# A change to a kernel

A Trainium2 kernel in raw Bass. Each change is traced through the code before it is run; then its result is given, and at the end why.

## The inputs

From the reference program:

~~~python
D_MODEL = 1024
BATCH = 1
SEQ = 512
DEPTH = 2
CHUNK = 64
Q_BLOCK = 128
EPS = 1e-6
ROPE_THETA = 10000.0
CONV_DIM = D_MODEL
CONV_W = 3
SSD_HEADS = 16
SSD_HEAD_DIM = 64
SSD_DIM = SSD_HEADS * SSD_HEAD_DIM
SSD_GROUPS = 2
SSD_STATE = 64
SSD_CONV_W = 4
SSD_CONV_DIM = SSD_DIM + 2 * SSD_GROUPS * SSD_STATE
IN_EVEN = 3 * CONV_DIM + SSD_DIM + SSD_CONV_DIM + SSD_HEADS
MIX_EVEN = CONV_DIM + SSD_DIM
DIFF_HEADS = 8
DIFF_HEAD_DIM = 64
D_FF = 2816
N_EXPERTS = 8
TOP_K = 2
MOE_BLOCK = 128
N_EVEN = (DEPTH + 1) // 2
N_ODD = DEPTH // 2
kernel_name = "hybrid_conv_ssd_diffattn_moe_trunk"
~~~

The reference program's inputs, by name, type and shape:

~~~text
x: float32 [1, 512, 1024]
even_norm_mix: float32 [1, 1024]
even_w_in: float32 [1, 1024, 5392]
even_conv_w: float32 [1, 3, 1024]
ssd_conv_w: float32 [1, 4, 1280]
ssd_conv_b: float32 [1, 1280]
ssd_dt_bias: float32 [1, 16]
ssd_a_log: float32 [1, 16]
ssd_d: float32 [1, 16]
ssd_norm_g: float32 [1, 1024]
even_w_out: float32 [1, 2048, 1024]
even_norm_ffn: float32 [1, 1024]
ffn_w_gate: float32 [1, 1024, 2816]
ffn_w_up: float32 [1, 1024, 2816]
ffn_w_down: float32 [1, 2816, 1024]
odd_norm_mix: float32 [1, 1024]
attn_w_qkv: float32 [1, 1024, 3072]
attn_q_norm: float32 [1, 64]
attn_k_norm: float32 [1, 64]
attn_lambda_q1: float32 [1, 64]
attn_lambda_k1: float32 [1, 64]
attn_lambda_q2: float32 [1, 64]
attn_lambda_k2: float32 [1, 64]
attn_sub_norm: float32 [1, 128]
attn_w_o: float32 [1, 1024, 1024]
odd_norm_ffn: float32 [1, 1024]
moe_w_router: float32 [1, 1024, 8]
moe_w_gate: float32 [1, 8, 1024, 2816]
moe_w_up: float32 [1, 8, 1024, 2816]
moe_w_down: float32 [1, 8, 2816, 1024]
~~~

## The kernel

This version passes the check below. Parts that the changes do not touch are left out, as marked.

~~~python
import math
import numpy as np
import concourse.bass as bass
from concourse import mybir
F32 = mybir.dt.float32
F32R = mybir.dt.float32r
I32 = mybir.dt.int32
U32 = mybir.dt.uint32
ALU = mybir.AluOpType
ACT = mybir.ActivationFunctionType
AX = mybir.AxisListType
P = 128
D = 1024
SEQ = 512
NT = SEQ // P
KD = D // P
EPS = 1e-6
SSD_HEADS, SSD_HD, SSD_N = 16, 64, 64
GROUP_HEADS = SSD_HEADS // 2
XBC_TILES = (D + 4 * SSD_N) // P
COL_CG, COL_HV, COL_Z, COL_XBC = D, 2 * D, 3 * D, 4 * D
COL_END = 4 * D + XBC_TILES * P + SSD_HEADS
HEADS, HD = 16, 64
# ... lines 24 to 30 stand in the diff
HALF_UNITS = (HALF_FT + 1) // 2
E = 8
CAP = 160
FREE = 132
SMALL = 3
WIDE = E - SMALL
WIDTHS = (CAP,) + (FREE,) * (WIDE - 1) + (P,) * SMALL
EXTRA = 7
MAXPASS = E + EXTRA
ROUNDS = FT // 2
WSLOTS = 4
S_CHUNKS = 6
# ... lines 43 to 49 left out
AHEAD = 3
# ... lines 51 to 58 left out
U_QKV = U_FF + 2 * FF_HALF
U_WO = U_QKV + 24
N_UNITS = U_WO + 8
# ... lines 62 to 67 left out
def build_trunk(nc, t, y_dram, h_slots):
    base = (nc.sbuf_base + 63) // 64 * 64
    top = nc.sbuf_usable_end
    def place(name, shape, dtype, offset):
        n = int(np.prod(shape[1:])) * 4
        assert base + offset + n <= top, (name, base + offset + n - top)
        return nc.alloc_sbuf_tensor_at(name, shape, dtype, offset=base + offset), offset + n
    x_sb, o = place("x_sb", [P, NT, D], F32, 0)
    act_a_hi, o = place("act_a_hi", [P, KD, SEQ], F32R, o)
    act_a_lo, o_b = place("act_a_lo", [P, KD, SEQ], F32R, o)
    act_b_hi, o = place("act_b_hi", [P, KD, SEQ], F32R, o_b)
    act_b_lo, o = place("act_b_lo", [P, KD, SEQ], F32R, o)
# ... lines 80 to 83 left out
    htmp, o = place("htmp", [P, D], F32, o)
    ident, o = place("ident", [P, P], F32, o)
# ... lines 86 to 90 left out
    stat, o = place("stat", [P, 64], F32, o)
    scratch = o
    xbcT, o = place("xbcT", [P, XBC_TILES, SEQ], F32, scratch)
# ... lines 94 to 106 left out
    conv_acc, cg_sb = htmp[:, 0:SEQ], htmp[:, SEQ:2 * SEQ]
    o_xs = scratch + XBC_TILES * SEQ * 4 + NT * D * 4
    xbc_in, o2 = place("xbc_in", [P, 2, 516], F32, o_xs)
    xbc_acc, o2 = place("xbc_acc", [P, 2, SEQ], F32, o2)
    dt_rows, o2 = place("dt_rows", [P, SEQ], F32, o2)
    rows_sb, o2 = place("rows_sb", [P, P], F32, o2)
    htmp2, o2 = place("htmp2", [P, D], F32, scratch + XBC_TILES * SEQ * 4)
    htmp3, o2 = place("htmp3", [P, D], F32, scratch + 65536 - D * 4)
    normed = {0: (htmp, htmp2), 2: (htmp, htmp3), 3: (htmp, htmp3)}
    ff_hi, o = place("ff_hi", [P, HALF_FT, SEQ], F32R, scratch)
    ff_lo, o = place("ff_lo", [P, HALF_FT, SEQ], F32R, o)
    ff_gate, o = place("ff_gate", [P, 2, SEQ], F32, o)
    ff_val, o = place("ff_val", [P, 2, SEQ], F32, o)
    q_tok, o = place("q_tok", [P, NT, D], F32, scratch)
    k_tok, o = place("k_tok", [P, NT, D], F32, o)
    v_tok, o = place("v_tok", [P, NT, D], F32, o)
    trig, o = place("trig", [P, NT, 2, 32], F32, o)
    rot_c, o = place("rot_c", [P, 2, NT, HD], F32, o)
    rot_s, o = place("rot_s", [P, 2, NT, HD], F32, o)
    att_small, o = place("att_small", [P, 8 * HD], F32, o)
    head_ss, o = place("head_ss", [P, 64], F32, o)
    rot_tmp, o = place("rot_tmp", [P, SEQ], F32, o_b)
    rot_sum, o = place("rot_sum", [P, SEQ], F32, o)
    sq_tmp, o = place("sq_tmp", [P, SEQ], F32, o)
    qT, o = place("qT", [P, KD, SEQ], F32, SEQ * NT * 4 * 2)
    kT, o = place("kT", [P, KD, SEQ], F32, o)
# ... lines 133 to 139 stand in the diff
    sq_dump, _ = place("sq_dump", [P, D], F32, scratch)
    ps = nc.alloc_psum_tensor("ps", [P, 8, 512], F32)
    def tile_of(n, j):
        return NT - 1 - j if n == 4 else j
    def flat(ap):
        return ap.bitcast(F32)
    sems = {}
    def sem(name):
        sems[name] = nc.alloc_semaphore(name)
        return sems[name]
    unit_in = [sem(f"unit_in{i}") for i in range(RAW_SLOTS)]
    hi_done, lo_done, unit_used = sem("hi_done"), sem("lo_done"), sem("unit_used")
# ... lines 152 to 162 left out
    z_evac = sem("z_evac")
    cg_evac, cghv_ready, bg_used, ya_hi, ya_lo = (sem("cg_evac"), sem("cghv_ready"), sem("bg_used"),
                                                  sem("ya_hi"), sem("ya_lo"))
    xs_turned, ssd_small, seg_done = sem("xs_turned"), sem("ssd_small"), sem("seg_done")
    xs_evac, es_ready, seg_exp = sem("xs_evac"), sem("es_ready"), sem("seg_exp")
    dtri_ready, xdt_ready, xw_ready = sem("dtri_ready"), sem("xdt_ready"), sem("xw_ready")
    mix_ready, ssd_out, state_ready = sem("mix_ready"), sem("ssd_out"), sem("state_ready")
    dx_ready, y_evac, y_sq, y_rms = sem("dx_ready"), sem("y_evac"), sem("y_sq"), sem("y_rms")
    acc_evac, v_evac, v_rest = sem("acc_evac"), sem("v_evac"), sem("v_rest")
    ff_silu, ff_mul, ff_hi_done, ff_lo_done = sem("ff_silu"), sem("ff_mul"), sem("ff_hi_done"), sem("ff_lo_done")
    lam_exp, qk_sq, qk_rms, qk_ready = sem("lam_exp"), sem("qk_sq"), sem("qk_rms"), sem("qk_ready")
    qk_root = sem("qk_root")
# ... lines 175 to 182 stand in the diff
    def feature_unit(w, c):
        return w[:, c:c + P].rearrange("(k p) n -> p k n", p=P), (KD, P)
    def token_unit(w, k0, c, n=2):
        return w[k0 * P:(k0 + n) * P, c:c + 512].rearrange("(k p) n -> p k n", p=P), (n, 512)
    w_in, w_out = t["even_w_in"][0], t["even_w_out"][0]
    w_gate, w_up, w_down = t["ffn_w_gate"][0], t["ffn_w_up"][0], t["ffn_w_down"][0]
    w_qkv, w_o = t["attn_w_qkv"][0], t["attn_w_o"][0]
    units = [feature_unit(w_in, COL_XBC + P * f) for f in range(XBC_TILES)]
    units += [feature_unit(w_in, COL_END - P)]
    units += [token_unit(w_in, 2 * k, COL_Z + 512 * g) for g in range(2) for k in range(4)]
    units += [feature_unit(w_in, c + P * a) for a in range(KD) for c in (COL_CG, COL_HV, 0)]
    units += [token_unit(w_out, 2 * k, 512 * g) for g in range(2) for k in range(8)]
# ... lines 195 to 206 left out
    for s, at in enumerate((scratch, scratch + 24576, NT * D * 4 + 24576, NT * D * 4)):
        wg, o = place(f"w_gate{s}", [P, KD, 2 * P], F32, at)
# ... lines 209 to 214 left out
    w_router, o = place("w_router", [P, KD, E], F32, scratch + 57344)
# ... lines 216 to 219 left out
    assert o <= scratch + 65536
    moe_ss = rt[:, 0:16]
    iota_e, iota_w = rt[:, 272:280], rt[:, 280:296]
    def load_expert_round(sp, e, r, s):
        wg, wu, wd = w_slots[s]
        c = slice(2 * P * r, 2 * P * (r + 1))
# ... lines 226 to 228 left out
    def turn_h(pe, tt):
        pe.wait_ge(h_made, tt + 1)
        for half in range(2):
# ... lines 232 to 234 left out
            for j in range(4):
                c = (4 * half + j) * P
                mm = pe.transpose(ps[:, 4 + i % 4, j * P:(j + 1) * P], h_tok[:, tt, c:c + P], ident[:])
# ... lines 238 to 241 left out
    def _(sp):
# ... lines 243 to 264 left out
        for u in range(N_UNITS):
# ... lines 266 to 281 left out
            if u == U_FF + 2 * FF_HALF - 6:
                sp.wait_ge(ff_lo_done, FT)
                sp.dma_start(trig[:], t["rope"].rearrange("(t p) a c -> p t a c", p=P)).then_inc(att_in, 16)
                for i, name in enumerate(("attn_q_norm", "attn_k_norm", "attn_lambda_q1", "attn_lambda_k1",
                                          "attn_lambda_q2", "attn_lambda_k2")):
                    sp.dma_start(att_small[:, HD * i:HD * i + HD],
# ... lines 288 to 292 left out
    def _(pe):
# ... lines 294 to 351 left out
        def turn(n, tt, source):
            pe.wait_ge(h_ready, NT * n + tt + 1)
            for half in range(2):
# ... lines 355 to 358 left out
                for j in range(4):
                    c = (4 * half + j) * P
                    mm = pe.transpose(ps[:, bank, j * P:(j + 1) * P], source(tile_of(n, tt))[:, c:c + P], ident[:])
# ... lines 362 to 366 left out
        def first_features(n, u0, bank_free=None):
            for half in range(2):
                turned_parts(n, 2 * half + 1)
                cut = slice(256 * half, 256 * half + 256)
# ... lines 371 to 438 left out
        pe.transpose(ps[:, 0, 0:N_ROWS], rows_sb[0:N_ROWS, :], ident[0:N_ROWS, 0:N_ROWS]).then_inc(rows_turned, 1)
# ... lines 440 to 447 left out
        for tt in range(NT):
            mm = pe.transpose(ps[:, 5, tt * P:(tt + 1) * P], dt_rows[:, tt * P:(tt + 1) * P], ident[:])
# ... lines 450 to 454 left out
        def ssd_first(c):
            ts = slice(c * P, (c + 1) * P)
# ... lines 457 to 463 left out
            for f in range(KD):
                pe.transpose(ps[:, 4 + f // 4, (f % 4) * P:(f % 4 + 1) * P], xbcT[:, f, ts], ident[:])
            pe.transpose(ps[:, 3, 0:P], xbcT[:, KD, ts], ident[:]).then_inc(xs_turned, 1)
# ... lines 467 to 470 left out
            for g in range(2):
                r = slice(64 * g, 64 * g + 64)
# ... lines 473 to 484 left out
        def ssd_second(c):
            ts = slice(c * P, (c + 1) * P)
# ... lines 487 to 494 left out
            if c >= 1:
                for g in range(2):
                    r = slice(64 * g, 64 * g + 64)
                    mm = pe.matmul(ps[:, 6 + g, :], xbcT[r, KD + 1, ts], state[r, :], start=True, stop=True)
            if c < NT - 1:
                pe.wait_ge(es_ready, c + 1)
                for g in range(2):
                    r = slice(64 * g, 64 * g + 64)
# ... lines 503 to 566 left out
        for i, source in enumerate((q_tok, k_tok)):
            for pair in range(PAIRS):
                n = 8 * i + pair
                if n >= 4:
                    pe.wait_ge(qk_evac[n % 2], n // 2 - 1)
                for tt in range(NT):
                    mm = pe.transpose(ps[:, n % 4, tt * P:(tt + 1) * P],
                                      source[:, tt, pair * P:(pair + 1) * P], ident[:])
                mm.then_inc(qk_turned, 1)
        pe.wait_ge(qk_evac[0], 8)
        pe.wait_ge(qk_evac[1], 8)
        pe.wait_ge(v_evac, 6)
        pe.wait_ge(v_rest, 2)
        def heads_tile(tt):
# ... lines 581 to 592 stand in the diff
                    pe.matmul(ps[:, b, 0:w], qT[r, pair, i * P:(i + 1) * P], kT[r, pair, 0:w],
                              start=True, stop=False, skip_group_check=True)
# ... lines 595 to 616 stand in the diff
        pe.wait_ge(heads_evac, N)
        def turn_h_two():
            pe.wait_ge(acc_evac, 44)
            turn_h(pe, 0)
            turn_h(pe, 1)
        token_out_last(G_WO + 1, U_WO + 4, KD, of(act_b_hi, act_b_lo), turn_h_two)
    @block.scalar
    def _(act):
        made = [0]
        def high_parts(upto):
            while made[0] <= min(upto, N_UNITS - 1):
                u = made[0]
# ... lines 629 to 631 left out
                act.activation(w_hi[:, u % HL_SLOTS, 0:size(u)], raw[:, u % RAW_SLOTS, 0:size(u)],
                               ACT.Copy).then_inc(hi_done, 1)
                made[0] += 1
        def after(u):
            high_parts(u + AHEAD)
            act.wait_ge(unit_used, u + 1)
        def root_mean_square(k, tt, dump):
            act.drain()
            act.activation(dump, x_sb[:, tt, :], ACT.Square, accum_out=stat[:, 8 * k + tt:8 * k + tt + 1])
            act.drain()
            act.activation(stat[:, 8 * k + 4 + tt:8 * k + 5 + tt], stat[:, 8 * k + tt:8 * k + tt + 1], ACT.Sqrt,
                           scale=1.0 / D, bias=stat[:, 60:61]).then_inc(rms_done, 1)
        def turned_high(n, hi, u0, scale=1.0, last_two=None):
            for tt in range(NT):
                if n == 0:
                    high_parts(tt)
                elif tt == 1:
                    high_parts(u0 + AHEAD)
                if last_two and tt == 2:
                    last_two()
                for half in range(2):
                    i = 8 * n + 2 * tt + half
                    act.wait_ge(turned, i + 1)
                    act.activation(hi[:, 4 * half:4 * half + 4, tile_of(n, tt) * P:(tile_of(n, tt) + 1) * P],
                                   ps[:, TURN_BANK[n] + (2 * tt + half) % 4, :].rearrange("p (a b) -> p a b", a=4),
                                   ACT.Copy, scale=scale).then_inc(hi_ev, 1)
        def load_root_table():
            act.activation(stat[:, 62:63], stat[:, 60:61], ACT.Sqrt)
# ... lines 660 to 666 left out
        def norm_by_tile(k, n, u0, tile_ready):
# ... lines 668 to 670 left out
            def high(tt):
                for half in range(2):
                    i = 8 * n + 2 * tt + half
                    act.wait_ge(turned, i + 1)
                    act.activation(act_a_hi[:, 4 * half:4 * half + 4, tt * P:(tt + 1) * P],
                                   ps[:, TURN_BANK[n] + i % 4, :].rearrange("p (a b) -> p a b", a=4),
                                   ACT.Copy).then_inc(hi_ev, 1)
# ... lines 678 to 690 left out
        for f in range(XBC_TILES + 1):
            if f < XBC_TILES:
# ... lines 693 to 695 left out
                act.activation(xbc_in[:, f % 2, 3:515], ps[:, f % 4, :], ACT.Copy).then_inc(xbc_evac, 1)
# ... lines 697 to 700 left out
        act.activation(dt_rows[:], ps[:, 4, :], ACT.Copy).then_inc(dt_evac, 1)
        for g in range(2):
            high_parts(U_Z + 4 * g + AHEAD)
# ... lines 704 to 709 left out
        act.activation(dts[:, 3, :], dts[:, 2, :], ACT.Exp, scale=-1.0)
        act.activation(small[:, 48:64], small[:, 16:32], ACT.Exp).then_inc(dt_exp, 1)
        def ssd_first(c):
# ... lines 713 to 716 left out
            act.activation(xs[:, 0:512], ps[:, 4, :], ACT.Copy)
            act.activation(xs[:, 512:1024], ps[:, 5, :], ACT.Copy)
            act.wait_ge(ssd_small, c + 1)
            act.activation(b_tok[:], ps[:, 3, 0:P], ACT.Copy).then_inc(xs_evac, 1)
# ... lines 721 to 723 left out
            act.activation(es[:], ps[:, 3, 128:176], ACT.Exp).then_inc(es_ready, 1)
# ... lines 725 to 728 left out
        def decays(c, h):
            act.wait_ge(seg_done, 4 * c + h + 1)
            act.activation(mix[:, 4 * h:4 * h + 4, :], ps[:, 6 + h % 2, :].rearrange("p (a b) -> p a b", a=4),
                           ACT.Exp).then_inc(seg_exp, 1)
        def ssd_second(c):
            act.wait_ge(y_evac, c + 1)
            for g in range(2):
                act.activation(xw[:, 512 * g:512 * g + 512], zs[:, c, 512 * g:512 * g + 512], ACT.Square,
                               accum_out=stat[:, 40 + 2 * c + g:41 + 2 * c + g])
            act.drain().then_inc(y_sq, 1)
        for a in range(KD):
# ... lines 740 to 742 left out
            act.activation(cg_sb, ps[:, 0, :], ACT.Copy).then_inc(cg_evac, 1)
            if a % 2:
                decays(a // 2, 2)
            high_parts(U_A + 3 * a + 2 + AHEAD)
# ... lines 747 to 750 left out
            act.activation(act_b_hi[:, a, :], conv_acc, ACT.Copy).then_inc(ya_hi, 1)
            if a == KD - 1:
                high_parts(U_OUT + 1 + AHEAD)
            (ssd_second if a % 2 else ssd_first)(a // 2)
        act.drain()
        act.activation(stat[:, 48:56], stat[:, 40:48], ACT.Sqrt, scale=2.0 / D,
                       bias=stat[:, 60:61]).then_inc(y_rms, 1)
# ... lines 758 to 761 left out
        for half in range(2):
            u0 = U_FF + half * FF_HALF
            for f in range(HALF_FT):
# ... lines 765 to 769 left out
                high_parts(u0 + 2 * f + 1 + AHEAD)
# ... lines 771 to 773 left out
                act.activation(ff_hi[:, f, :], ff_val[:, n % 2, :], ACT.Copy).then_inc(ff_hi_done, 1)
            high_parts(min(u0 + FF_HALF - 1 + AHEAD, U_QKV - 1))
# ... lines 776 to 778 left out
        act.activation(head_ss[:, 34:36], head_ss[:, 32:34], ACT.Exp).then_inc(lam_exp, 1)
        for g in range(6):
            for i in range(4):
                high_parts(U_QKV + 4 * g + i + AHEAD)
            act.wait_ge(unit_used, U_QKV + 4 * g + 4)
            if g < 4:
                for tt in range(NT):
# ... lines 786 to 790 left out
                    act.activation(head_ss[:, 8:16], head_ss[:, 0:8], ACT.Sqrt, scale=1.0 / HD,
                                   bias=stat[:, 60:61]).then_inc(qk_root, 1)
                    if tt in (1, 2):
                        high_parts(U_QKV + 4 * (g + 1) + AHEAD + tt - 1)
            else:
                for tt in range(NT if g == 4 else 2):
                    act.activation(v_tok[:, tt, 512 * (g - 4):512 * (g - 4) + 512], ps[:, 4 * (g % 2) + tt, :],
                                   ACT.Copy).then_inc(v_evac, 1)
            if g == 3:
                act.activation(stat[:, 62:63], stat[:, 60:61], ACT.Exp)
        for n in range(0, 16, 2):
            act.wait_ge(qk_turned, n + 1)
# ... lines 803 to 809 stand in the diff
                act.wait_ge(bias_ready, n + 1)
# ... lines 811 to 833 stand in the diff
        act.activation(head_ss[:, 32:40], head_ss[:, 0:8], ACT.Sqrt, scale=1.0 / P,
                       bias=stat[:, 60:61]).then_inc(o_rms, 1)
        turned_high(4, act_b_hi, U_WO, small[:, 63:64])
        high_parts(N_UNITS - 1)
        def moe_roots(tt):
            act.wait_ge(acc_evac, 45 + tt)
            act.drain()
            act.activation(sq_dump[:], x_sb[:, tt, :], ACT.Square, accum_out=moe_ss[:, tt:tt + 1])
            act.drain()
            act.activation(moe_ss[:, 4 + tt:5 + tt], moe_ss[:, tt:tt + 1], ACT.Sqrt, scale=1.0 / D,
                           bias=stat[:, 60:61]).then_inc(moe_rms, 1)
        def keep_hT(tt):
            for half in range(2):
                i = 2 * tt + half
                act.wait_ge(h_turned, i + 1)
                act.activation(hT[:, 4 * half:4 * half + 4, tt * P:(tt + 1) * P],
                               ps[:, 4 + i % 4, :].rearrange("p (a b) -> p a b", a=4), ACT.Copy).then_inc(hT_made, 1)
# ... lines 851 to 859 left out
    def _(pool):
        made = [0]
        def low_parts(upto):
            while made[0] <= min(upto, N_UNITS - 1):
                u = made[0]
                pool.wait_ge(hi_done, u + 1)
                pool.tensor_tensor(w_lo[:, u % HL_SLOTS, 0:size(u)], raw[:, u % RAW_SLOTS, 0:size(u)],
                                   flat(w_hi[:, u % HL_SLOTS, 0:size(u)]), ALU.subtract).then_inc(lo_done, 1)
                made[0] += 1
        pool.memset(ones[:], 1.0)
        pool.memset(ident[:], 0.0)
        pool.drain()
        pool.affine_select(ident[:], ident[:], [[-1, P]], ALU.not_equal, 1.0, base=0, channel_multiplier=1)
# ... lines 873 to 877 left out
        low_parts(U_A + AHEAD - 1)
# ... lines 879 to 908 left out
        for a in range(KD):
# ... lines 910 to 912 left out
            low_parts(U_A + 3 * a + 2 + AHEAD)
            pool.wait_ge(ya_hi, a + 1)
            pool.tensor_tensor(act_b_lo[:, a, :], conv_acc, flat(act_b_hi[:, a, :]),
                               ALU.subtract).then_inc(ya_lo, 1)
            (ssd_second if a % 2 else ssd_first)(a // 2)
        pool.iota(iota_e, [[1, 8]], base=0, channel_multiplier=0, allow_small_or_imprecise_dtypes=True)
        pool.iota(iota_w, [[1, 16]], base=0, channel_multiplier=0, allow_small_or_imprecise_dtypes=True)
        low_parts(U_FF + AHEAD - 1)
        for half in range(2):
            u0 = U_FF + half * FF_HALF
            for f in range(HALF_FT):
                n = half * HALF_FT + f
                low_parts(u0 + 2 * f + 1 + AHEAD)
                pool.wait_ge(ff_hi_done, n + 1)
# ... lines 927 to 932 stand in the diff
        def norm(k):
            n = (0, 2, 3)[k]
            dve.wait_ge(gain_in, 16 * (n + 1))
            for tt in range(NT):
                dve.wait_ge(rms_done, 4 * k + tt + 1)
                r = stat[:, 8 * k + 4 + tt:8 * k + 5 + tt]
                dve.reciprocal(r, r)
                dve.drain()
                if tt >= 2:
                    dve.wait_ge(turned, 8 * n + 2 * tt - 2)
                dve.scalar_tensor_tensor(normed[n][tt % 2][:], x_sb[:, tt, :], r, gain[:], ALU.mult,
                                         ALU.mult).then_inc(h_ready, 1)
# ... lines 945 to 950 left out
        def turned_low(n, tt, hi, lo, scale=1.0):
            cut = slice(tile_of(n, tt) * P, (tile_of(n, tt) + 1) * P)
            for half in range(2):
                dve.wait_ge(hi_ev, 8 * n + 2 * tt + half + 1)
                dve.scalar_tensor_tensor(lo[:, 4 * half:4 * half + 4, cut],
                                         ps[:, TURN_BANK[n] + (2 * tt + half) % 4, :].rearrange(
                                             "p (a b) -> p a b", a=4), scale, flat(hi[:, 4 * half:4 * half + 4, cut]),
                                         ALU.mult, ALU.subtract).then_inc(lo_ev, 1)
        def add_tile(g, tt, c0):
            xx = x_sb[:, tt, c0:c0 + 512]
            dve.tensor_tensor(xx, ps[:, 4 * (g % 2) + tt, :], xx, ALU.add).then_inc(acc_evac, 1)
        def norm_tile(k, n, tt):
            dve.wait_ge(rms_done, 4 * k + tt + 1)
            r = stat[:, 8 * k + 4 + tt:8 * k + 5 + tt]
# ... lines 965 to 990 left out
        def add_to_x(g, last_unit, c0):
            dve.wait_ge(unit_used, last_unit + 1)
            for tt in range(NT):
                xx = x_sb[:, tt, c0:c0 + 512]
                dve.tensor_tensor(xx, ps[:, 4 * (g % 2) + tt, :], xx, ALU.add).then_inc(acc_evac, 1)
        dve.memset(stat[:, 60:61], EPS)
# ... lines 997 to 1000 left out
        for f in range(XBC_TILES):
# ... lines 1002 to 1006 left out
            dve.tensor_scalar(acc, src[:, 0:512], w[0], col(R_SBIAS + f), ALU.mult, ALU.add)
            for j in range(1, 4):
                dve.drain()
                ins = dve.scalar_tensor_tensor(acc, src[:, j:j + 512], w[j], acc, ALU.mult, ALU.add)
# ... lines 1011 to 1014 left out
        dve.tensor_tensor(v3, ps[:, 5, :].rearrange("p (t c) -> p t c", t=NT)[:, :, P - 16:P],
                          small[:, 0:16].unsqueeze(1).to_broadcast([P, NT, 16]), ALU.add)
# ... lines 1017 to 1021 left out
        dve.tensor_scalar(r, u, 2.0, None, ALU.add)
# ... lines 1023 to 1030 left out
        for m in (15, 13, 11, 9, 7, 5, 3):
            dve.drain()
            dve.scalar_tensor_tensor(s, s, 1.0 / m, q, ALU.add, ALU.mult)
        dve.drain()
        dve.scalar_tensor_tensor(s, s, 1.0, r, ALU.add, ALU.mult)
# ... lines 1036 to 1038 left out
        dve.scalar_tensor_tensor(dts[:, 0, :], dts[:, 0, :], 0.0, s, ALU.max, ALU.add)
# ... lines 1040 to 1055 left out
        def ssd_second(c):
# ... lines 1057 to 1060 left out
            every = slice(0, P)
# ... lines 1062 to 1066 left out
            if c < NT - 1:
                if c == 0:
                    dve.tensor_copy(state[:], ps[:, 3, :]).then_inc(state_ready, 1)
                else:
                    for g in range(2):
                        r = slice(64 * g, 64 * g + 64)
                        dve.tensor_tensor(grouped(state[r, :]), grouped(state[r, :]), spread(r, 32 + 8 * g), ALU.mult)
                    dve.drain()
                    dve.tensor_tensor(state[:], ps[:, 3, :], state[:], ALU.add).then_inc(state_ready, 1)
            dve.wait_ge(dx_ready, c + 1)
            for g in range(2):
                dve.tensor_tensor(xw[:, 512 * g:512 * g + 512], ps[:, 4 + g, :], xw[:, 512 * g:512 * g + 512], ALU.add)
            dve.drain()
            if c >= 1:
                dve.tensor_tensor(xw[:], xw[:], xdt[:], ALU.add)
                dve.drain()
            dve.tensor_tensor(zs[:, c, :], zs[:, c, :], xw[:], ALU.mult).then_inc(y_evac, 1)
        for a in range(KD):
# ... lines 1085 to 1094 left out
            for j in (1, 2):
                dve.drain()
                dve.scalar_tensor_tensor(conv_acc, conv_in[:, j:j + 512], w[j], conv_acc, ALU.mult, ALU.add)
# ... lines 1098 to 1105 left out
        dve.reciprocal(stat[:, 48:56], stat[:, 48:56])
        dve.drain()
        for c in range(NT):
            for g in range(2):
                z = zs[:, c, 512 * g:512 * g + 512]
                ins = dve.scalar_tensor_tensor(z, z, stat[:, 48 + 2 * c + g:49 + 2 * c + g],
# ... lines 1112 to 1118 left out
        for half in range(2):
            u0 = U_FF + half * FF_HALF
            for f in range(HALF_FT):
                n = half * HALF_FT + f
                dve.wait_ge(unit_used, u0 + 2 * f + 2)
                dve.wait_ge(ff_silu, n + 1)
                if n >= 2:
                    dve.wait_ge(ff_lo_done, n - 1)
                dve.tensor_tensor(ff_val[:, n % 2, :], ps[:, HID_BANK[half] + 2 * (n % 2) + 1, :], ff_gate[:, n % 2, :],
                                  ALU.mult).then_inc(ff_mul, 1)
            add_to_x(G_DOWN[half], u0 + 2 * HALF_FT + HALF_UNITS - 1, 0)
            if half == 0:
# ... lines 1131 to 1136 stand in the diff
            cos, sin = trig[:, :, 0, :], trig[:, :, 1, :]
            dve.tensor_tensor(rot_c[:, i, :, 0:32], cos, b1, ALU.mult)
            dve.tensor_tensor(rot_c[:, i, :, 32:64], cos, b2, ALU.mult)
            dve.scalar_tensor_tensor(rot_s[:, i, :, 0:32], sin, -1.0, b2, ALU.mult, ALU.mult)
            dve.tensor_tensor(rot_s[:, i, :, 32:64], sin, b1, ALU.mult)
        for m in range(2):
            a1, a2 = (att_small[:, HD * (2 + 2 * m + j):HD * (3 + 2 * m + j)] for j in (0, 1))
            dve.tensor_tensor(a1, a1, a2, ALU.mult)
            dve.drain()
            dve.reduce_sum(head_ss[:, 32 + m:33 + m], a1, AX.X)
        dve.drain().then_inc(lam_exp, 1)
        dve.wait_ge(lam_exp, 2)
        dve.tensor_tensor(head_ss[:, 36:37], head_ss[:, 35:36], head_ss[:, 34:35], ALU.subtract)
        dve.drain()
        dve.tensor_scalar(stat[:, 61:62], head_ss[:, 36:37], -LAMBDA_INIT, None, ALU.add)
# ... lines 1152 to 1158 stand in the diff
            for tt in range(NT):
                n = 4 * g + tt
                bank = ps[:, 4 * (g % 2) + tt, :].rearrange("p (h d) -> p h d", h=8)
                c3 = rot_c[:, i, tt, :].unsqueeze(1).to_broadcast([P, 8, HD])
                s3 = rot_s[:, i, tt, :]
                tmp, tot = (b[:].rearrange("p (h d) -> p h d", h=8) for b in (rot_tmp, rot_sum))
                dve.wait_ge(qk_sq, n + 1)
                dve.reduce_sum(head_ss[:, 0:8], sq_tmp[:].rearrange("p (h d) -> p h d", h=8),
                               AX.X).then_inc(qk_rms, 1)
                dve.tensor_tensor(tot, bank, c3, ALU.mult)
                dve.tensor_tensor(tmp[:, :, 0:32], bank[:, :, 32:64],
                                  s3[:, 0:32].unsqueeze(1).to_broadcast([P, 8, 32]), ALU.mult)
# ... lines 1171 to 1173 left out
                dve.tensor_tensor(tot, tot, tmp, ALU.add)
                dve.wait_ge(qk_root, n + 1)
                dve.reciprocal(head_ss[:, 16:24], head_ss[:, 8:16])
                dve.drain()
                dve.tensor_tensor(dst[:, tt, 512 * (g % 2):512 * (g % 2) + 512].rearrange("p (h d) -> p h d", h=8),
                                  tot, head_ss[:, 16:24].unsqueeze(2).to_broadcast([P, 8, HD]),
                                  ALU.mult).then_inc(qk_ready, 1)
                dve.drain()
        items = [(pair, i) for i in reversed(range(NT)) for pair in range(PAIRS)]
        N = len(items)
        dve.wait_ge(unit_used, U_QKV + 24)
        for tt in (2, 3):
            dve.tensor_copy(v_tok[:, tt, 512:1024], ps[:, 4 + tt, :]).then_inc(v_rest, 1)
        for n in range(1, 16, 2):
            dve.wait_ge(qk_turned, n + 1)
            dve.tensor_copy((qT, kT)[n // 8][:, n % 8, :], ps[:, n % 4, :]).then_inc(qk_evac[1], 1)
        dve.tensor_scalar(small[:, 63:64], small[:, 63:64], 1.0 - LAMBDA_INIT, None, ALU.mult)
        def heads_norm(j):
            tt = NT - 1 - j
            if j in (0, NT - 1):
                dve.wait_ge(o_rms, 1 + (j > 0))
                c = slice(40, 64) if j == 0 else slice(32, 40)
                dve.reciprocal(head_ss[:, c], head_ss[:, c])
                dve.drain()
            v = o_tok[:, tt, :].rearrange("p (h d) -> p h d", h=8)
            dve.tensor_tensor(v, v, head_ss[:, 32 + 8 * tt:40 + 8 * tt].unsqueeze(2).to_broadcast([P, 8, P]),
# ... lines 1200 to 1237 stand in the diff
        add_to_x(G_WO, U_WO + 3, 0)
        def moe_norm(tt):
            dve.wait_ge(moe_rms, tt + 1)
            r = moe_ss[:, 4 + tt:5 + tt]
            dve.reciprocal(r, r)
            dve.drain()
            dve.scalar_tensor_tensor(h_tok[:, tt, :], x_sb[:, tt, :], r, gain[:], ALU.mult,
                                     ALU.mult).then_inc(h_made, 1)
        dve.wait_ge(gain_in, 80)
        for tt in (0, 1):
            dve.wait_ge(tile_sum, 7 + tt)
            add_tile(G_WO + 1, tt, 512)
# ... lines 1250 to 1257 left out
    return dict(block=block, turn_h=turn_h, h_tok=h_tok, hT=hT, hT_made=hT_made, acc_evac=acc_evac, scratch=scratch, x_sb=x_sb, sem=sem, place=place, ps=ps, gain=gain, gain_in=gain_in, ident=ident, ones=ones,
                t_incl=t_incl, stat=stat, w_slots=w_slots, gate_in=gate_in, up_in=up_in, down_in=down_in, moe_in=moe_in, w_router=w_router,
                rt=rt, idx=idx, top_i=top_i, pass_t=pass_t, load_expert_round=load_expert_round,
                t_moe=(t["moe_w_gate"][0], t["moe_w_up"][0], t["moe_w_down"][0]))
def build_experts(nc, out, y_dram, h_slots, x_sb, sem, place, ps, gain, gain_in, ident, ones, t_incl, stat,
                  w_slots, gate_in, up_in, down_in, moe_in, w_router, rt, idx, top_i, pass_t, load_expert_round,
                  block, turn_h, h_tok, hT, hT_made, acc_evac, scratch, t_moe):
# ... lines 1265 to 1270 left out
    place_no, o3 = place("place_no", [P, CAP], F32, scratch + 49152)
    pick, _ = place("pick", [P, NT, CAP], F32, o3)
# ... lines 1273 to 1279 left out
    y_higher, _ = place("y_higher", [P, NT, D], F32, NT * D * 4)
    w_home = (scratch, scratch + 24576, NT * D * 4 + 24576, NT * D * 4)
# ... lines 1282 to 1293 left out
    s_x0_lo, _ = place("s_x0_lo", [P, KD, P], F32R, o_s)
# ... lines 1295 to 1349 left out
    def _(sp):
# ... lines 1351 to 1364 left out
        def load_small(t):
# ... lines 1366 to 1376 left out
            for r in range(S_CHUNKS):
                c = slice(512 * r, min(512 * r + 512, FT * P))
# ... lines 1379 to 1429 left out
        for tt in range(NT):
# ... lines 1431 to 1434 left out
    def _(pe):
        def keep_clock(n, bank):
            for _ in range(n):
                pe.matmul(ps[:, bank, :], ident[:], x_sb[:, 0, 0:512], start=True, stop=True)
# ... lines 1439 to 1470 left out
        def turn_x_main():
            for k in range(KD):
                mm = pe.transpose(ps[:, 6 + k // 4, (k % 4) * P:(k % 4 + 1) * P], x_rows[:, k * P:(k + 1) * P],
                                  ident[:])
            mm.then_inc(x_turned, 1)
        def turn_x_rest(bank=6):
            for k in range(KD):
                mm = pe.transpose(ps[:, bank, k * CAP2:(k + 1) * CAP2], x_rows2[0:CAP2, k * P:(k + 1) * P],
                                  ident[0:CAP2, 0:CAP2])
            mm.then_inc(x_turned, 1)
        def turn_y(lo, n, bank=6):
            for k in range(KD):
                mm = pe.transpose(ps[0:n, bank + k // 4, (k % 4) * P:(k % 4 + 1) * P], yT[:, k, lo:lo + n], ident[:])
# ... lines 1484 to 1536 left out
        def small_pass(t):
# ... lines 1538 to 1543 left out
            def hidden_cols(u0, r, bank, then=None):
                n = 512 if r < S_CHUNKS - 1 else 256
                per = 1024 // n
                for i in range(chunk_units(r)):
                    wait_low(pe, u0 + i)
                    for j in range(per):
                        k = per * i + j
                        mm = products(ps[:, bank, 0:n], xh[:, k, :], xl[:, k, :], u0 + i, slice(n * j, n * j + n),
# ... lines 1552 to 1555 left out
            def turn_hidden(r):
# ... lines 1557 to 1564 left out
                for b in range(chunk_units(r)):
                    mm = pe.transpose(ps[:, 6 + r % 2, b * P:(b + 1) * P], s_hid[:, r % 2, b * P:(b + 1) * P], ident[:])
                mm.then_inc(s_hid_turned, 1)
            def down_rows(r, then=None):
# ... lines 1569 to 1571 left out
                for i in range(chunk_units(r)):
                    wait_low(pe, u0 + i)
                    c = slice(i * P, (i + 1) * P)
                    for h in range(2):
                        mm = products(ps[:, h, :], s_hid_hi[:, r % 2, c], s_hid_lo[:, r % 2, c], u0 + i,
                                      slice(512 * h, 512 * h + 512), r == 0 and i == 0, 4 * r + i == FT - 1)
# ... lines 1578 to 1642 left out
    def _(act):
        act.wait_ge(gate_diff, 1)
        act.activation(gdiff[:, 4:8], gdiff[:, 0:4], ACT.Exp).then_inc(gate_exp, 1)
        act.activation(table_spare, gdiff[:, 0:4], ACT.Silu)
        for b in range(2):
            act.wait_ge(picked, b + 1)
            act.activation(xT[:, 3 * b:3 * b + 3, :], ps[:, b, 0:3 * CAP].rearrange("p (a b) -> p a b", a=3),
                           ACT.Copy).then_inc(xT_started, 1)
        def gate_act(f, bank):
            act.activation(silu_g[:, f % 2, :], ps[:, bank, 0:CAP], ACT.Silu).then_inc(silu_done, 1)
        def copy_y(dst, rows, bank=6):
            for h in range(2):
                ins = act.activation(dst[0:rows, 512 * h:512 * h + 512], ps[0:rows, bank + h, :], ACT.Copy)
            ins.then_inc(y_copied, 1)
        def small_x_high(t):
            act.wait_ge(x_turned, 2 * WIDE + t + 1)
            for h in range(2):
                act.activation(s_x_hi[t % 2][:, 4 * h:4 * h + 4, :], ps[:, 6 + h, :].rearrange("p (a b) -> p a b", a=4),
                               ACT.Copy).then_inc(s_x_high, 1)
        made = [0]
        def high_parts(upto):
            while made[0] <= min(upto, SMALL * S_UNITS - 1):
# ... lines 1665 to 1671 left out
                act.activation(s_hi[u % S_HL][:], s_raw[q % S_RAW][:, u % 2, :], ACT.Copy).then_inc(s_high, 1)
                made[0] += 1
        def small_pass(t):
            def hidden_high(r):
# ... lines 1676 to 1678 left out
                act.activation(s_hid_hi[:, r % 2, 0:n], ps[:, 6 + r % 2, 0:n], ACT.Copy).then_inc(s_hid_high, 1)
# ... lines 1680 to 1704 left out
        def small_y_copy(t, h):
# ... lines 1706 to 1709 left out
            act.activation(y_rows[:, 512 * h:512 * h + 512], ps[:, h, :], ACT.Copy).then_inc(s_y_copied, 1)
# ... lines 1711 to 1745 left out
    def _(pool):
# ... lines 1747 to 1769 left out
    def _(dve):
        dve.memset(ones8, 1.0)
        dve.tensor_scalar(back_no, iota_e, -1.0, float(E - 1), ALU.mult, ALU.add)
# ... lines 1773 to 1775 left out
        for tt in range(NT):
# ... lines 1777 to 1779 left out
        for tt in range(NT):
# ... lines 1781 to 1791 left out
        dve.tensor_tensor(sel, onehot[:, 0:32], onehot[:, 32:64], ALU.add).then_inc(sel_made, 1)
        dve.wait_ge(ranked, 1)
        dve.reduce_sum(cnt, ps[:, 7, 64:96].rearrange("p (t e) -> p e t", t=NT), AX.X)
        dve.tensor_copy(rank, ps[:, 7, 0:32])
        dve.drain()
        dve.scalar_tensor_tensor(key, cnt, float(E), back_no, ALU.mult, ALU.add)
# ... lines 1798 to 1811 left out
        dve.reduce_sum(mine, w3, AX.X)
        dve.wait_ge(places_ready, 1)
        dve.drain()
        for tt in range(NT):
# ... lines 1816 to 1820 left out
        dve.reduce_sum(pos, work.rearrange("p (e j) -> p e j", e=8), AX.X)
        dve.drain()
        dve.memset(width_e, float(WIDTHS[-1]))
        for p in range(E - 1):
            if WIDTHS[p] > WIDTHS[p + 1]:
                dve.tensor_scalar(more, pos, p + 0.5, float(WIDTHS[p] - WIDTHS[p + 1]), ALU.is_lt, ALU.mult)
                dve.drain()
                dve.tensor_tensor(width_e, width_e, more, ALU.add)
# ... lines 1829 to 1832 left out
        for k in range(1, (SEQ - WIDTHS[-1] + CAP - 1) // CAP):
            dve.drain()
            dve.scalar_tensor_tensor(more, first_more, float(CAP * k), more, ALU.is_gt, ALU.add)
        dve.drain()
        dve.tensor_tensor_scan(end, ones8, more, 0.0, ALU.mult, ALU.add)
# ... lines 1838 to 1842 left out
        dve.tensor_scalar(delta_e, first_more, float(CAP), float(E * CAP), ALU.mult, ALU.add)
# ... lines 1844 to 1857 left out
        dve.tensor_tensor(r3, r3, base_e.unsqueeze(1).to_broadcast([P, NT, E]), ALU.add)
        dve.drain()
        dve.tensor_tensor(rank, rank, over, ALU.add)
# ... lines 1861 to 1864 left out
        dve.reduce_sum(slot_f, work.rearrange("p (j e) -> p j e", j=8), AX.X)
# ... lines 1866 to 1871 left out
        dve.tensor_scalar(slot_i, chosen, -1.0, None, ALU.add)
# ... lines 1873 to 1877 left out
        dve.reduce_sum(pass_e, s3[:, :, 0:E].rearrange("p e w -> p w e"), AX.X)
# ... lines 1879 to 1882 left out
        dve.tensor_scalar(gdiff[:, 8:12], gdiff[:, 4:8], 1.0, None, ALU.add)
# ... lines 1884 to 1893 left out
        for k in range(2):
            dve.tensor_tensor(gate[:, 4 * k:4 * k + 4], work[:, 8 * k:8 * k + 4], work[:, 8 * k + 4:8 * k + 8], ALU.add)
# ... lines 1896 to 1916 left out
        def low_parts(upto):
            while made[0] <= min(upto, SMALL * S_UNITS - 1):
                u = made[0]
                low_part(dve, u).then_inc(s_low, 1)
                made[0] += 1
        def small_pass(t):
# ... lines 1923 to 1928 left out
            for r in range(S_CHUNKS):
                g = t * S_CHUNKS + r
                n = 512 if r < S_CHUNKS - 1 else 256
                if t == 0 and r == 0:
                    low_parts(2)
                    dve.wait_ge(down_done, WIDE * ROUNDS)
                    copy_acc()
                low_parts(up_unit(t, r) - 1 + S_AHEAD)
# ... lines 1937 to 1940 left out
                low_parts(up_unit(t, r) + chunk_units(r) - 1 + S_AHEAD)
# ... lines 1942 to 1949 left out
                if r >= 1:
                    low_parts(down_unit(t, r - 1) + chunk_units(r - 1) - 1 + S_AHEAD)
# ... lines 1952 to 1992 left out
        for k, got in enumerate((y_lower, y_higher)):
            for tt in range(NT):
# ... lines 1995 to 1998 left out
                ins = dve.scalar_tensor_tensor(x_sb[:, tt, :], got[:, tt, :], gate[:, j:j + 1], x_sb[:, tt, :],
                                               ALU.mult, ALU.add)
# ... lines 2001 to 2012 left out
def rope_table():
    inv = (1.0 / (10000.0 ** (np.arange(0, HD, 2, dtype=np.float32) / HD))).astype(np.float32)
    ang = np.arange(SEQ, dtype=np.float32)[:, None] * inv[None, :]
    return np.stack([np.cos(ang), np.sin(ang)], axis=1).astype(np.float32)
def kernel(**inputs):
# ... lines 2018 to 2026 left out
    t["rope"] = nc.dram_tensor("in_rope", (SEQ, 2, HD // 2), F32, kind="ExternalInput").ap()
    out = nc.dram_tensor("out_x", (1, SEQ, D), F32, kind="ExternalOutput").ap()
    build(nc, t, out)
    return run_bass_kernel_spmd(nc, [arrays], core_ids=[0]).results[0]["out_x"]
~~~

## The check

Each version is built for the chip and then run in the instruction-level simulator with its race detector on. The run must end, and the outputs must be finite and agree with the reference within bounds. A version can fail by a data race, a semaphore race, a deadlock, NaN or inf, wrong values, a read of memory that it has not written, or a refusal by the build. The simulator fills memory that was never written with NaN and refuses most reads of bytes that still belong to an earlier tile.

## Change 1, to the kernel above

~~~diff
--- before.py
+++ after.py
@@ -24,7 +24,7 @@
 PAIRS = HEADS // 2
 SCALE = 1.0 / math.sqrt(HD)
 LAMBDA_INIT = 0.8 - 0.6 * math.exp(-0.3)
-NEG = -1e30
+MASKED = 1e30
 FF = 2816
 FT = FF // P
 HALF_FT = FT // 2
@@ -133,7 +133,7 @@
     probs, o = place("probs", [P, 2, 2, SEQ], F32, scratch)
     diff, o = place("diff", [P, 2, SEQ], F32, o)
     diffT, o = place("diffT", [P, 2, SEQ], F32, o)
-    soft, _ = place("soft", [P, 4, 8], F32, scratch + 65536)
+    soft, _ = place("soft", [P, 8, 8], F32, scratch + 65536)
     o_tok, o = place("o_tok", [P, NT, D], F32, scratch + NT * D * 4)
     h_tok, _ = place("h_tok", [P, NT, D], F32, NT * D * 4)
     hT, _ = place("hT", [P, KD, SEQ], F32, 2 * NT * D * 4)
@@ -175,8 +175,9 @@
     qk_turned, qk_evac = sem("qk_turned"), (sem("q_evac_even"), sem("q_evac_odd"))
     scores_done, bias_ready, exp_done, diff_ready = (sem("scores_done"), sem("bias_ready"),
                                                      sem("exp_done"), sem("diff_ready"))
-    diff_turned, diffT_ready, heads_out, heads_evac = (sem("diff_turned"), sem("diffT_ready"),
-                                                       sem("heads_out"), sem("heads_evac"))
+    diff_turned, heads_out, heads_evac = sem("diff_turned"), sem("heads_out"), sem("heads_evac")
+    diffT_ready = (sem("diffT_even"), sem("diffT_odd"))
+    share_ready, o_sq, o_sum = sem("share_ready"), sem("o_sq"), sem("o_sum")
     o_rms = sem("o_rms")
     tile_sum = sem("tile_sum")
     moe_rms, h_made, h_turned, hT_made = sem("moe_rms"), sem("h_made"), sem("h_turned"), sem("hT_made")
@@ -581,12 +582,12 @@
             return o_tok[:, tt, :]
         items = [(pair, i) for i in reversed(range(NT)) for pair in range(PAIRS)]
         N = len(items)
-        for n in range(N + 3):
+        for n in range(N + 4):
             if n < N:
                 pair, i = items[n]
                 w = P * (i + 1)
                 if n >= 2:
-                    pe.wait_ge(exp_done, 2 * (n - 1))
+                    pe.wait_ge(exp_done, n - 1)
                 for m in range(2):
                     r = slice(64 * m, 64 * m + 64)
                     b = 2 * (n % 2) + m
@@ -595,22 +596,22 @@
                     mm = pe.matmul(ps[:, b, w - 64:w], att_small[r, 0:P], att_small[r, P:P + 64],
                                    start=False, stop=True, skip_group_check=True)
                 mm.then_inc(scores_done, 1)
-            if 2 <= n < N + 2:
-                pair, i = items[n - 2]
-                pe.wait_ge(diff_ready, n - 1)
-                if n >= 4:
-                    pe.wait_ge(diffT_ready, n - 3)
+            if 3 <= n < N + 3:
+                pair, i = items[n - 3]
+                pe.wait_ge(diff_ready, n - 2)
+                if n >= 5:
+                    pe.wait_ge(diffT_ready[(n - 5) % 2], (n - 5) // 2 + 1)
                 for b in range(i + 1):
-                    mm = pe.transpose(ps[:, 4 + n % 2, b * P:(b + 1) * P],
-                                      diff[:, n % 2, b * P:(b + 1) * P], ident[:])
+                    mm = pe.transpose(ps[:, 4 + (n - 3) % 2, b * P:(b + 1) * P],
+                                      diff[:, (n - 3) % 2, b * P:(b + 1) * P], ident[:])
                 mm.then_inc(diff_turned, 1)
-            if n >= 3:
-                pair, i = items[n - 3]
-                pe.wait_ge(diffT_ready, n - 2)
-                if n >= 5:
-                    pe.wait_ge(heads_evac, n - 4)
+            if n >= 4:
+                pair, i = items[n - 4]
+                pe.wait_ge(diffT_ready[(n - 4) % 2], (n - 4) // 2 + 1)
+                if n >= 6:
+                    pe.wait_ge(heads_evac, n - 5)
                 for b in range(i + 1):
-                    mm = pe.matmul(ps[:, 6 + (n - 3) % 2, 0:P], diffT[:, (n - 3) % 2, b * P:(b + 1) * P],
+                    mm = pe.matmul(ps[:, 6 + (n - 4) % 2, 0:P], diffT[:, (n - 4) % 2, b * P:(b + 1) * P],
                                    v_tok[:, b, pair * P:(pair + 1) * P], start=(b == 0), stop=(b == i))
                 mm.then_inc(heads_out, 1)
         first_tokens(4, U_WO, heads_tile, act_b_hi, act_b_lo)
@@ -803,7 +804,7 @@
             act.activation((qT, kT)[n // 8][:, n % 8, :], ps[:, n % 4, :], ACT.Copy).then_inc(qk_evac[0], 1)
         items = [(pair, i) for i in reversed(range(NT)) for pair in range(PAIRS)]
         N = len(items)
-        for n in range(N + 3):
+        for n in range(N + 5):
             if n < N:
                 pair, i = items[n]
                 w = P * (i + 1)
@@ -811,23 +812,24 @@
                 if n >= 2:
                     act.wait_ge(diff_ready, n - 1)
                 for m in range(2):
-                    act.activation(probs[:, n % 2, m, 0:w], ps[:, 2 * (n % 2) + m, 0:w], ACT.Exp, scale=SCALE,
-                                   bias=soft[:, n % 4, m:m + 1], accum_out=soft[:, n % 4, 2 + m:3 + m])
-                    act.drain().then_inc(exp_done, 1)
-            if 2 <= n < N + 2:
-                pair, i = items[n - 2]
+                    act.activation(probs[:, n % 2, m, 0:w], ps[:, 2 * (n % 2) + m, 0:w], ACT.Exp, scale=-1.0,
+                                   bias=soft[:, n % 8, m:m + 1], accum_out=soft[:, n % 8, 2 + m:3 + m])
+                act.drain().then_inc(exp_done, 1)
+            if 3 <= n < N + 3 and n % 2:
+                pair, i = items[n - 3]
                 w = P * (i + 1)
-                act.wait_ge(diff_turned, n - 1)
-                if n >= 4:
-                    act.wait_ge(heads_out, n - 3)
-                act.activation(diffT[:, n % 2, 0:w], ps[:, 4 + n % 2, 0:w], ACT.Copy).then_inc(diffT_ready, 1)
-            if n >= 3:
-                pair, i = items[n - 3]
-                act.wait_ge(heads_evac, n - 2)
+                act.wait_ge(diff_turned, n - 2)
+                if n >= 5:
+                    act.wait_ge(heads_out, n - 4)
+                act.activation(diffT[:, 0, 0:w], ps[:, 4, 0:w], ACT.Copy).then_inc(diffT_ready[0], 1)
+            if n >= N - PAIRS + 5:
+                pair, i = items[n - 5]
+                act.wait_ge(heads_evac, n - 4)
                 act.drain()
                 act.activation(sq_tmp[:, 0:P], o_tok[:, i, pair * P:(pair + 1) * P], ACT.Square,
                                accum_out=head_ss[:, 8 * i + pair:8 * i + pair + 1])
             if n == N - 1:
+                act.wait_ge(o_sum, NT - 1)
                 act.activation(head_ss[:, 40:64], head_ss[:, 8:32], ACT.Sqrt, scale=1.0 / P,
                                bias=stat[:, 60:61]).then_inc(o_rms, 1)
         act.drain()
@@ -927,6 +929,27 @@
                 pool.tensor_tensor(ff_lo[:, f, :], ff_val[:, n % 2, :], flat(ff_hi[:, f, :]),
                                    ALU.subtract).then_inc(ff_lo_done, 1)
             low_parts(u0 + FF_HALF - 1 + AHEAD)
+        low_parts(U_WO + 3)
+        items = [(pair, i) for i in reversed(range(NT)) for pair in range(PAIRS)]
+        N = len(items)
+        def square_half(k, h):
+            tt, c = NT - 1 - k, slice(512 * h, 512 * h + 512)
+            pool.wait_ge(heads_evac, PAIRS * (k + 1))
+            pool.tensor_tensor(htmp[:, c], o_tok[:, tt, c], o_tok[:, tt, c], ALU.mult).then_inc(o_sq, 1)
+        for n in range(N):
+            pair, i = items[n]
+            w = P * (i + 1)
+            b = n % 2
+            pool.wait_ge(share_ready, n + 1)
+            if n >= 2:
+                pool.wait_ge(diff_turned, n - 1)
+            pool.scalar_tensor_tensor(diff[:, b, 0:w], probs[:, b, 1, 0:w], soft[:, n % 8, 6:7], probs[:, b, 0, 0:w],
+                                      ALU.mult, ALU.add).then_inc(diff_ready, 1)
+            k, at = (n - 12) // PAIRS, (n - 12) % PAIRS
+            if 0 <= k < NT - 1 and at < 2:
+                if at == 0 and k:
+                    pool.wait_ge(o_sum, k)
+                square_half(k, at)
         low_parts(N_UNITS - 1)
     @block.vector
     def _(dve):
@@ -1131,6 +1154,8 @@
                 add_to_x(G_DOWN[0] + 1, u0 + FF_HALF - 1, 512)
         add_and_norm(2, G_DOWN[1] + 1, U_QKV - 1)
         dve.wait_ge(att_in, 128)
+        dve.tensor_scalar(att_small[:, 0:HD], att_small[:, 0:HD], -SCALE, None, ALU.mult)
+        dve.drain()
         for i in range(2):
             g1, g2 = att_small[:, HD * i:HD * i + 32], att_small[:, HD * i + 32:HD * i + 64]
             b1, b2 = (g.unsqueeze(1).to_broadcast([P, NT, 32]) for g in (g1, g2))
@@ -1152,7 +1177,7 @@
         dve.memset(att_small[:, 0:192], 0.0)
         dve.drain()
         for r in (0, 64):
-            dve.memset(att_small[r:r + 1, 0:64], NEG)
+            dve.memset(att_small[r:r + 1, 0:64], MASKED)
             dve.memset(att_small[r:r + 1, 128:192], 1.0)
         for g in range(4):
             dst, i = (q_tok, k_tok)[g // 2], g // 2
@@ -1200,38 +1225,40 @@
                               ALU.mult).then_inc(h_ready, 1)
             if j >= 2:
                 turned_low(4, j - 2, act_b_hi, act_b_lo, small[:, 63:64])
-        for n in range(N + 3):
+        for n in range(N + 4):
             if n < N:
                 pair, i = items[n]
                 w = P * (i + 1)
-                s2 = soft[:, n % 4, :]
                 dve.wait_ge(scores_done, n + 1)
-                for m in range(2):
-                    dve.reduce_max(s2[:, 6 + m:7 + m], ps[:, 2 * (n % 2) + m, 0:w], AX.X)
-                dve.drain()
-                dve.tensor_scalar(s2[:, 0:2], s2[:, 6:8], -SCALE, None, ALU.mult).then_inc(bias_ready, 1)
+                dve.tensor_reduce(soft[:, n % 8, 0:2], ps[:, 2 * (n % 2):2 * (n % 2) + 2, 0:w], AX.X, ALU.min
+                                  ).then_inc(bias_ready, 1)
+            if 3 <= n < N + 3 and n % 2 == 0:
+                pair, i = items[n - 3]
+                w = P * (i + 1)
+                dve.wait_ge(diff_turned, n - 2)
+                if n >= 5:
+                    dve.wait_ge(heads_out, n - 4)
+                dve.tensor_copy(diffT[:, 1, 0:w], ps[:, 5, 0:w]).then_inc(diffT_ready[1], 1)
+            if n >= 4:
+                pair, i = items[n - 4]
+                dve.wait_ge(heads_out, n - 3)
+                dve.tensor_scalar(o_tok[:, i, pair * P:(pair + 1) * P], ps[:, 6 + (n - 4) % 2, 0:P],
+                                  soft[:, (n - 4) % 8, 4:5], None, ALU.mult).then_inc(heads_evac, 1)
             if 1 <= n <= N:
-                pair, i = items[n - 1]
-                w = P * (i + 1)
-                b = (n - 1) % 2
-                s2 = soft[:, (n - 1) % 4, :]
-                dve.wait_ge(exp_done, 2 * n)
+                s2 = soft[:, (n - 1) % 8, :]
+                dve.wait_ge(exp_done, n)
                 dve.reciprocal(s2[:, 4:6], s2[:, 2:4])
                 dve.drain()
-                dve.tensor_scalar(s2[:, 5:6], s2[:, 5:6], s2[:, 2:3], stat[:, 61:62], ALU.mult, ALU.mult)
-                if n >= 3:
-                    dve.wait_ge(diff_turned, n - 2)
-                dve.drain()
-                dve.scalar_tensor_tensor(diff[:, b, 0:w], probs[:, b, 1, 0:w], s2[:, 5:6], probs[:, b, 0, 0:w],
-                                         ALU.mult, ALU.add).then_inc(diff_ready, 1)
-            if n >= 3:
-                pair, i = items[n - 3]
-                dve.wait_ge(heads_out, n - 2)
-                dve.tensor_scalar(o_tok[:, i, pair * P:(pair + 1) * P], ps[:, 6 + (n - 3) % 2, 0:P],
-                                  soft[:, (n - 3) % 4, 4:5], None, ALU.mult).then_inc(heads_evac, 1)
+                dve.scalar_tensor_tensor(s2[:, 6:7], s2[:, 5:6], stat[:, 61:62], s2[:, 2:3], ALU.mult, ALU.mult
+                                         ).then_inc(share_ready, 1)
+            if n in (15, 23, 31):
+                k = n // PAIRS - 1
+                i = NT - 1 - k
+                dve.wait_ge(o_sq, 2 * (k + 1))
+                dve.reduce_sum(head_ss[:, 8 * i:8 * i + 8], htmp[:].rearrange("p (h d) -> p h d", h=8), AX.X
+                               ).then_inc(o_sum, 1)
             if n > N:
                 heads_norm(n - N - 1)
-        heads_norm(NT - 2)
         heads_norm(NT - 1)
         for j in (NT - 2, NT - 1):
             turned_low(4, j, act_b_hi, act_b_lo, small[:, 63:64])
~~~

### Trace

1. The hunks, in order.
- `NEG` becomes `MASKED = 1e30`.
- `soft` grows from [P,4,8] to [P,8,8] at scratch+65536.
- `diffT_ready` splits into two semaphores; `share_ready`, `o_sq`, `o_sum` are new.
- PE: `exp_done` threshold is n-1; transposes move to lag 3 (banks 4, 5) and head products to lag 4 (banks 6, 7), range N+4.
- ACT: the exponential has scale -1.0, one drain and increment per item; it copies `diffT` slot 0 only on odd n; squares remain for the last 8 items; it waits `o_sum` before the first roots.
- Pool: `low_parts(U_WO + 3)`, then a loop making `diff` and squares in `htmp`, then `low_parts(N_UNITS - 1)`.
- DVE: q gain times -SCALE; mask value; min reduce over two banks; `diffT` slot 1; share; `reduce_sum` of squares; one `heads_norm(NT - 2)` call goes.

2. Sign and mask. The q gain `att_small[:, 0:HD]` is multiplied by -SCALE and drained before `rot_c`/`rot_s` use it, so the scores in PSUM are -SCALE·q·k. The mask row adds +1e30. The min is minus the largest true score, and `scale=-1.0` with that bias gives exp(s - max), with masked entries at exp(-1e30) = 0. The later memset of `att_small[:, 0:192]` comes after the gains are consumed on the same engine, and the old code already had it there. Values agree.

3. `soft` indices. Columns 0:2 are written by the reduce, 2:4 by `accum_out`, 4:6 by the reciprocal, 6 by the share. Item n reuses slot n%8 of item n-8. Its last reader is the DVE evacuation at trip n-4, and the `dve.drain()` later in that trip stands between it and the reduce of trip n. The pool read of item n-8 is covered because ACT waits `diff_ready` each trip. The bytes run from scratch+65536 to +65792, growth 128. The share is (1/sum1)·stat61·sum0, the old formula. `s2[:, 4:6]` is drained before being read. No fault.

4. `diffT` parity. Item j has slot j%2. Trip n=3 on ACT (odd) handles item 0, slot 0, bank 4. Trip n=4 on DVE handles item 1, slot 1, bank 5. PE item 0 waits `diffT_ready[0]` >= 1; item 1 waits `diffT_ready[1]` >= 1; item 31 (n=35) waits `diffT_ready[1]` >= 16. Even items 0..30 give 16 increments of the first, odd items 1..31 give 16 of the second. For reuse of bank 4 at n=5 PE waits `diffT_ready[0]` >= 1, which is item 0. Each semaphore has one incrementing engine. Closed.

5. Scores against probs. PE trip n waits `exp_done` >= n-1, meaning item n-2 has been read out of banks 2(n%2) and +1. The min reduce of item n-2 precedes its exponential through `bias_ready`. ACT overwrites `probs[n%2]` only after `diff_ready` >= n-1, when pool has finished item n-2. Ordered.

6. Pool's new operands: `probs`, `soft`, `diff`, `o_tok`, `htmp` all lie in SBUF, so the Trainium skill's PSUM bar on GpSimd is not touched. `htmp` was last used for the n=3 norm, whose transposes precede the attention loop. Squares: n=12, 13 wait `heads_evac` >= 8; DVE reaches evacuation of item 7 at trip 11, needing diffs through item 8, which are done. DVE n=15 waits `o_sq` >= 2; pool delivers these at its trips 12 and 13. At pool n=20, `o_sum` >= 1 comes from DVE trip 15, which needs no later pool work. At n=28, 29 the last halves are issued, and DVE n=31 waits 6. ACT at n=31 waits `o_sum` >= 3, from DVE trip 31, whose other waits are `exp_done` >= 31 (ACT trip 30) and `heads_out` >= 28. Those precede. This part of the pipeline does not lock by itself.

7. Removed `heads_norm(NT - 2)`: the range is now N+4, so trips n=33, 34, 35 call `heads_norm(0), (1), (2)`, and the one after the loop is 3. Four calls, as before (old trips 33, 34 gave 0 and 1).

8. ACT tail. For n from 29 to 36, items 24 to 31 (i=0) are squared after `heads_evac` >= n-4; n=36 waits 32. The squares of tiles 3, 2, 1 come from `o_sum`. Complete.

9. The first new line on pool: `low_parts(U_WO + 3)`. Can it finish before the attention loop? Its body has `while made[0] <= min(upto, ...)` and `pool.wait_ge(hi_done, u + 1)`, so unit U_WO+3 itself is included and needs `hi_done` >= U_WO+4. `hi_done` is raised in ACT's `high_parts(upto)`, also inclusive.

10. ACT's highest unit before its attention loop. The QKV loop calls `high_parts(U_QKV + 4 * g + i + AHEAD)`. First trip g=0, i=0: U_QKV+3. Middle g=3, i=3: U_QKV+18. Last g=5, i=3: U_QKV+20+3+3 = U_QKV+26. With `U_WO = U_QKV + 24` and `AHEAD = 3`, that is U_WO+2. The extra call under `if tt in (1, 2)` reaches at most U_QKV+16+3+1 = U_QKV+20. Units 0..U_WO+2 leave `hi_done` at U_WO+3, one short.

11. Where does ACT make unit U_WO+3? Between the QKV loop and the attention loop stand only the exp table load and the qT/kT copies. The attention loop, whose whole body is printed, has no `high_parts`. After it comes `turned_high(4, act_b_hi, U_WO, ...)`; there, `elif tt == 1: high_parts(u0 + AHEAD)` gives U_WO+3. It is therefore issued only after all attention trips. The omitted ACT lines 786 to 790 sit in the g < 4 branch, and nothing printed points to a higher unit there.

12. Following the stall. Pool's units U_WO, U_WO+1, U_WO+2 can be made; then it waits `hi_done` >= U_WO+4. ACT runs n=0 and n=1, then at n=2 meets `act.wait_ge(diff_ready, n - 1)` = 1. `diff_ready` is now incremented only by pool's `scalar_tensor_tensor`, after that `low_parts`. Pool waits for ACT and ACT waits for pool. PE stops at n=3 on `diff_ready` >= 1 at the latest, DVE soon after. In the old code DVE made `diff`, so pool's wait in `low_parts(N_UNITS - 1)` blocked nothing in attention.

13. Weighing. Steps 2 to 8 find the arithmetic, slots and parity sound. The cycle of steps 9 to 12 rests on printed constants and on queue order within ACT and pool, and holds on every schedule. It strikes before any attention difference is made. The forecast is a deadlock: pool stands on `hi_done` for unit U_WO+3 while ACT stands on `diff_ready` for item 0.

Verdict before the run: it deadlocks (chance of passing: 4 in 100).

### Result

The version was refused by the build.

~~~text
ValueError: I-7437: Engine Pool is invalid for TensorScalarPtr instruction. Must be DVE. A scalar_tensor_tensor runs only on the Vector engine (DVE), and the compiler refuses the program. Use nc.vector.scalar_tensor_tensor
  line 2056, in kernel: build(nc, t, out)
  line 2039, in build: build_experts(nc, out, y_dram, h_slots, **build_trunk(nc, t, y_dram, h_slots))
  line 861, in build_trunk: @block.gpsimd
  line 946, in _: pool.scalar_tensor_tensor(diff[:, b, 0:w], probs[:, b, 1, 0:w], soft[:, n % 8, 6:7], probs[:, b, 0, 0:w],
~~~

## Trying a fix

The build refuses `pool.scalar_tensor_tensor(diff[:, b, 0:w], ...)` at line 946: the message allows that instruction on the Vector engine only. The change set it off by moving the making of `diff` to Pool. A repair must form the share times `probs[:, b, 1, 0:w]`, plus `probs[:, b, 0, 0:w]`, from forms Pool accepts. `tensor_tensor` already runs there, so a broadcast share, a drain and an add keep the work on Pool; one increment on the add covers both. The refusal also hides the cycle of steps 9 to 12: before attention ACT raises `hi_done` only to U_WO + 3, while `low_parts(U_WO + 3)` waits for U_WO + 4 and ACT then waits for `diff_ready`. The bound must be U_WO + 2; the closing `low_parts(N_UNITS - 1)` makes the rest.

~~~diff
--- before.py
+++ after.py
@@ -930,5 +930,5 @@
                                    ALU.subtract).then_inc(ff_lo_done, 1)
             low_parts(u0 + FF_HALF - 1 + AHEAD)
-        low_parts(U_WO + 3)
+        low_parts(U_WO + 2)
         items = [(pair, i) for i in reversed(range(NT)) for pair in range(PAIRS)]
         N = len(items)
@@ -944,6 +944,9 @@
             if n >= 2:
                 pool.wait_ge(diff_turned, n - 1)
-            pool.scalar_tensor_tensor(diff[:, b, 0:w], probs[:, b, 1, 0:w], soft[:, n % 8, 6:7], probs[:, b, 0, 0:w],
-                                      ALU.mult, ALU.add).then_inc(diff_ready, 1)
+            pool.tensor_tensor(diff[:, b, 0:w], probs[:, b, 1, 0:w], soft[:, n % 8, 6:7].to_broadcast([P, w]),
+                               ALU.mult)
+            pool.drain()
+            pool.tensor_tensor(diff[:, b, 0:w], diff[:, b, 0:w], probs[:, b, 0, 0:w],
+                               ALU.add).then_inc(diff_ready, 1)
             k, at = (n - 12) // PAIRS, (n - 12) % PAIRS
             if 0 <= k < NT - 1 and at < 2:
~~~

Both Pool instructions are now `tensor_tensor`, the drain orders the product before the add, and `diff_ready` still rises once per item after all reads. Pool can enter attention with `hi_done` at U_WO + 3. New risk lies in broadcasting a [P, 1] slice over w columns. The vector block was not yet built, so the argument order of `tensor_reduce` or a missed ordering on `htmp` or `diffT` could still show. Counts and waits otherwise close, so a pass is likelier than not. Chance of passing: 76 in 100.

The patched version passed the check.

The run confirms both edits together: the build accepts them and the simulator ends with matching values; no chip ran them. The patch cures the fault for the check. It gives up only the fused multiply-add: Pool issues two instructions and a drain. No run tested the new bound alone. "The bound must be U_WO + 2" is too strict: that is the highest bound that avoids the cycle, and by the printed lines U_WO + 1 would avoid it too. "A repair must" is too strict as well: making `diff` with `dve.scalar_tensor_tensor` again would also clear the refusal, though it would take back the move to Pool.

## Why change 1 failed

The deciding rule comes from the message: "A scalar_tensor_tensor runs only on the Vector engine (DVE)". The removed code issued this multiply-add as `dve.scalar_tensor_tensor`, and that is what kept it legal. The builder raises the error at the call, so no semaphore, slot or value plays a part.

The line `low_parts(U_WO + 3)` is new with the change. The old code had only `low_parts(N_UNITS - 1)` there, which was harmless because Pool's loop made nothing past the QKV units that attention waited for.

On a chip. The build refuses this version, so no program exists and nothing reaches a chip.

The trace in hindsight. Step 6 went wrong. It is headed "Pool's new operands" and says that all of them "lie in SBUF", so it tested memory and never the instruction. The diff shows the operation changing engine: a removed `dve.scalar_tensor_tensor` returns as `pool.scalar_tensor_tensor`. The printed pool code of the passing kernel computes only with `tensor_tensor`, `memset`, `affine_select` and `iota`. That contrast called for a legality question, though only the message supplies the rule.

The stall of steps 9 to 12 recounts correctly on the printed lines, but no run showed it, because the build stops first. Step 13 therefore ranked it wrongly as the first failure. Step 11 also has a small slip: the exp table load stands under `if g == 3:` inside the QKV loop, not after it, which changes no unit count. Step 6 has one too: the waits of DVE trip 31 also include `scores_done` >= 32, which PE raises in its trip 31 after `exp_done` >= 30, so the conclusion stands. The patched version does not have the stall: `low_parts(U_WO + 2)` needs only `hi_done` at U_WO+3.

To carry over. When a change moves an operation from DVE to Pool, check that Pool may issue that very instruction, not only that its operands lie in SBUF. In raw Bass, rank a refusal by the build ahead of any deadlock, since it comes before the simulator runs.
